# A change to a kernel

A Trainium2 kernel in Tile for eight cores. Each change is traced through the code before it is run; then its result is given, and at the end why.

## The inputs

From the reference program:

~~~python
D_MODEL = 2048
BATCH = 1
SEQ = 256
DEPTH = 2
CHUNK = 64
EPS = 1e-6
N_EVEN = (DEPTH + 1) // 2
N_ODD = DEPTH // 2
GMLP_BLOCK = 128
A_HEADS = 8
A_HEAD_DIM = D_MODEL // 2 // A_HEADS
D_A = A_HEADS * A_HEAD_DIM
POOL_WINDOWS = (2, 4, 8, 16)
B_GROUPS = len(POOL_WINDOWS)
B_GROUP_DIM = D_MODEL // 2 // B_GROUPS
D_B = B_GROUPS * B_GROUP_DIM
C_HEADS = 16
Q_LORA = 512
KV_LORA = 512
NOPE_DIM = 128
ROPE_DIM = 64
V_DIM = 128
ROPE_THETA = 10000.0
Q_BLOCK = 128
D_FF = -(-8 * D_MODEL // (3 * 256)) * 256
kernel_name = "hybrid_gmlp_pool_mla_stream_trunk"
_drawn_inputs = setup_float32
def setup_float32(seed: int = 0) -> dict:
    key = jax.random.key(0)
    ks = jax.random.split(key, 24)
    f32 = jnp.float32
    def w(k, shape, fan_in):
        return jax.random.normal(k, shape, f32) * (fan_in ** -0.5)
    def gain(k, shape):
        return 1.0 + 0.05 * jax.random.normal(k, shape, f32)
    return {
        'x': jax.random.normal(ks[0], (BATCH, SEQ, D_MODEL), f32),
        'g_mix': gain(ks[1], (DEPTH, D_MODEL)),
        'g_ffn': gain(ks[2], (DEPTH, D_MODEL)),
        'g_final': gain(ks[3], (D_MODEL,)),
        'w_in_ab': w(ks[4], (N_EVEN, D_MODEL, 2 * D_A + D_B), D_MODEL),
        'g_v': gain(ks[5], (N_EVEN, D_A)),
        'w_s': w(ks[6], (N_EVEN, A_HEADS, GMLP_BLOCK, GMLP_BLOCK), GMLP_BLOCK),
        'b_s': 1.0 + 0.1 * jax.random.normal(ks[7], (N_EVEN, A_HEADS, GMLP_BLOCK), f32),
        'w_pool': w(ks[8], (N_EVEN, B_GROUPS, B_GROUP_DIM, B_GROUP_DIM), B_GROUP_DIM),
        'pool_scale': 1.0 + 0.1 * jax.random.normal(ks[9], (N_EVEN, D_B), f32),
        'w_out_ab': w(ks[10], (N_EVEN, D_A + D_B, D_MODEL), D_A + D_B),
        'w_in_c': w(ks[11], (N_ODD, D_MODEL, Q_LORA + KV_LORA + ROPE_DIM), D_MODEL),
        'g_cq': gain(ks[12], (N_ODD, Q_LORA)),
        'g_ckv': gain(ks[13], (N_ODD, KV_LORA)),
        'w_uq': w(ks[14], (N_ODD, Q_LORA, C_HEADS * (NOPE_DIM + ROPE_DIM)), Q_LORA),
        'w_ukv': w(ks[15], (N_ODD, KV_LORA, C_HEADS * (NOPE_DIM + V_DIM)), KV_LORA),
        'w_out_c': w(ks[16], (N_ODD, C_HEADS * V_DIM, D_MODEL), C_HEADS * V_DIM),
        'w_gate': w(ks[17], (DEPTH, D_MODEL, D_FF), D_MODEL),
        'w_up': w(ks[18], (DEPTH, D_MODEL, D_FF), D_MODEL),
        'w_down': w(ks[19], (DEPTH, D_FF, D_MODEL), D_FF),
    }
def setup_float32(seed=0):
    import zlib
    import numpy as np
    out = dict(_drawn_inputs(seed))
    spreads = {}
    factors = {'g_v': 3.106, 'g_cq': 8.0, 'g_ckv': 6.845}
    for name, (base, spread) in spreads.items():
        noise = np.random.default_rng([zlib.crc32(name.encode()), seed]).standard_normal(out[name].shape)
        drawn = base * np.exp(spread * noise) if base else spread * noise
        out[name] = __import__('jax').numpy.asarray(drawn.astype(out[name].dtype))
    for name, factor in factors.items():
        out[name] = (out[name] * factor).astype(out[name].dtype)
    return out
def setup_inputs():
    return {k: jnp.asarray(v).astype(jnp.bfloat16) for k, v in setup_float32(0).items()}
~~~

## The kernel

This version passes the check below. Parts that the changes do not touch are left out, as marked.

~~~python
import numpy as np
from contextlib import ExitStack
from concourse import mybir
import concourse.bass as bass
from concourse.libnrt import PhysicalAddress, get_dma_mask_from_physical, logical_to_physical_core_id
BF = mybir.dt.bfloat16
HF = mybir.dt.float16
F32 = mybir.dt.float32
ALU = mybir.AluOpType
ACTF = mybir.ActivationFunctionType
AX = mybir.AxisListType
BACKLOG = 2.6
NSEM = 37
A8 = ("core_a", "core_b", "hbm")
GROUPS = [list(range(8))]
EPS = 1e-6
WINDOWS = (2, 4, 8, 16)
def input_shard_spec():
    return {
        "g_ffn": (None, A8),
        "g_final": (A8,),
        "g_v": (None, A8),
# ... lines 23 to 34 left out
def band_table():
    t = np.arange(256)
    out = np.zeros((4, 128, 384), np.float16)
    for g, win in enumerate(WINDOWS):
        b = np.zeros((256, 256), np.float32)
        for tt in t:
            cnt = min(tt + 1, win)
            b[max(0, tt - win + 1):tt + 1, tt] = 1.0 / cnt
            b[tt, tt] -= 1.0
        out[g, :, 0:256] = b[0:128, :]
        out[g, :, 256:384] = b[128:256, 128:256]
    return out
def rope_table():
    pos = np.arange(256, dtype=np.float32)
    inv = (10000.0 ** (-np.arange(0, 64, 2, dtype=np.float32) / 64)).astype(np.float32)
    ang = inv[:, None] * pos[None, :]
    c, s = np.cos(ang), np.sin(ang)
    cos = np.concatenate([c, c, c, c], 0)
    sin = np.concatenate([-s, s, -s, s], 0)
    key = np.stack([np.concatenate([c, c], 0).T.reshape(2, 128, 64), np.concatenate([-s, s], 0).T.reshape(2, 128, 64)], 2)
    key = key.transpose(1, 0, 2, 3).reshape(128, 256)
    return np.concatenate([cos, sin, key], 1).astype(np.float32)
def kernel(tc, ins, outs):
    nc = tc.nc
    out = outs[0]
    ET = mybir.EngineType
    es = ExitStack()
    with es:
        W = es.enter_context(tc.sbuf_pool(name="w", bufs=1))
        C = es.enter_context(tc.sbuf_pool(name="c", bufs=1))
        T = es.enter_context(tc.sbuf_pool(name="t", bufs=2))
        P = es.enter_context(tc.psum_pool(name="p", bufs=1))
        es.enter_context(tc.manual_schedule(engines={ET.PE, ET.SP, ET.Pool, ET.DVE, ET.Activation}))
        band_d = nc.inline_tensor(band_table().reshape(4 * 128, 384), name="bandtab")
        rope_d = nc.inline_tensor(rope_table(), name="ropetab")
        eye_d = nc.inline_tensor(np.eye(128, dtype=np.float32), name="eyetab")
        def gup(nm, dt=F32):
            return P.tile([128, 512 if dt == F32 else 1024], dt, name=nm, tag="gu", bufs=6)
        def sm(nm, dt=F32):
            return P.tile([128, 512 if dt == F32 else 1024], dt, name=nm, tag="sm", bufs=2)
        SYNC = mybir.DependencyInfo(mybir.DependencyClass.Sync, mybir.DependencyReason.DATA)
        queue = []
        def ld(o, i, cost, limit=BACKLOG, after=None):
            d = nc.sync.dma_start(out=o, in_=i)
            if after is not None:
                tc.add_manual_dep(d.ins, after.ins.name, SYNC)
            queue.append((d, cost))
            total = 0.0
            for prev, c in reversed(queue):
                total += c
                if total > limit:
                    if prev is not d:
                        tc.add_manual_dep(d.ins, prev.ins.name, SYNC)
                    break
            return d
        w8 = W.tile([128, 16, 256], BF, name="xinw", tag="w_oc")
        xin = w8[:].rearrange("p k n -> p (k n)").rearrange("p (b f) -> p b f", b=2)
        eye = C.tile([128, 128], F32, name="eye")
        eyeb = C.tile([128, 128], BF, name="eyeb")
        gm = C.tile([16, 128], BF, name="gm")
        gr = C.tile([16, 128], BF, name="gr")
        gf = C.tile([128, 32], F32, name="gf")
        nc.sync.dma_start(out=eye[:], in_=eye_d[:, :])
        nc.scalar.dma_start(out=gm[:], in_=ins["g_mix"][0].rearrange("(j p) -> j p", p=128))
        ld(xin[:, 0, :], ins["x"][0, 0:128, :], 1.45, 99)
        nc.scalar.dma_start(out=xin[:, 1, :], in_=ins["x"][0, 128:256, :])
        pid = nc.sync.partition_id()
        G_MIX1, G_FFN, G_V, G_POOL, G_C = 16, 18, 22, 23, 24
        s1 = W.tile([128, 24 * 512], BF, name="s1", tag="s1")
        w_in = s1[:, 0:8192].rearrange("p (k n) -> p k n", k=16)
        w_oab = s1[:, 8192:12288].rearrange("p (k n) -> p k n", k=16)
        winab = ins["w_in_ab"][0].rearrange("(k p) n -> p k n", p=128)
        for kk in range(0, 16, 8):
            ld(w_in[:, kk:kk + 8, 256:384], winab[:, kk:kk + 8, bass.ds(1024 + pid * 128, 128)], 1.46, 99)
        ws_in = C.tile([128, 128], BF, name="ws_in")
        nc.sync.dma_start(out=ws_in[:], in_=ins["w_s"][0, 0])
        for kk in range(0, 16, 8):
            ld(w_in[:, kk:kk + 8, 384:512], winab[:, kk:kk + 8, bass.ds(pid * 128, 128)], 1.46, 5.0)
        for kk in range(0, 16, 4):
            ld(w_in[:, kk:kk + 4, 0:256], winab[:, kk:kk + 4, bass.ds(2048 + (pid // 2) * 256, 256)], 0.8, 5.0)
        nc.sync.dma_start(out=gr[0:2, :], in_=ins["g_mix"][1, bass.ds(pid * 256, 256)].rearrange("(j p) -> j p", p=128))
        nc.sync.dma_start(out=gr[2:6, :], in_=ins["g_ffn"][:, :].rearrange("l (j p) -> (l j) p", p=128))
        nc.sync.dma_start(out=gr[6:7, :], in_=ins["g_v"][:, :])
        nc.sync.dma_start(out=gr[7:8, :], in_=ins["pool_scale"][:, :])
        nc.sync.dma_start(out=gr[8:12, :], in_=ins["g_cq"][0].rearrange("(k p) -> k p", p=128))
        nc.sync.dma_start(out=gr[12:16, :], in_=ins["g_ckv"][0].rearrange("(k p) -> k p", p=128))
        bsb = C.tile([128, 128], BF, name="bsb")
        nc.sync.dma_start(out=bsb[:], in_=ins["b_s"][0, 0:1, :].to_broadcast([128, 128]))
        band = C.tile([128, 384], HF, name="band")
        nc.sync.dma_start(out=band[:], in_=band_d[bass.ds((pid // 2) * 128, 128), :])
        wp = C.tile([128, 2, 128], BF, name="wp")
        nc.sync.dma_start(out=wp[:], in_=ins["w_pool"][0, 0].rearrange("(k p) n -> p k n", p=128))
        xown = C.tile([128, 2, 256], BF, name="xown")
        ld(xown[:], ins["x"][0, :, bass.ds(pid * 256, 256)].rearrange("(b p) f -> p b f", p=128), 0.3)
        oab4 = ins["w_out_ab"][0].rearrange("(k p) n -> p k n", p=128)
        for kk in (0, 4, 8, 12):
            ld(w_oab[:, kk:kk + 4, :], oab4[:, kk:kk + 4, :], 0.8)
        def load_gu(layer, after=None):
            wg = W.tile([128, 16, 704], BF, name=f"wg{layer}", tag="wg")
            wu = W.tile([128, 16, 704], BF, name=f"wu{layer}", tag="wu")
            g4 = ins["w_gate"][layer].rearrange("(k p) n -> p k n", p=128)
            u4 = ins["w_up"][layer].rearrange("(k p) n -> p k n", p=128)
            for kt in range(16):
                limit = 2.2 if layer == 1 and kt < 7 else BACKLOG
                ld(wg[:, kt, :], g4[:, kt, :], 0.55, limit, after=after if kt == 3 else None)
                ld(wu[:, kt, :], u4[:, kt, :], 0.55, limit)
            return wg, wu
        def load_wd(layer, wd):
            src = ins["w_down"][layer].rearrange("(r f) n -> r f n", r=8)
            def tail():
                for r in range(8):
                    ld(wd[16 * r:16 * r + 16, 0:4, :], src[r, 640:704, :].rearrange("(p q) n -> p q n", q=4), 0.1)
            tail()
            for i in range(5):
                for h in range(2):
                    ld(wd[:, 4 + 8 * i + 4 * h:8 + 8 * i + 4 * h, :], src[4 * h:4 * h + 4, 128 * i:128 * i + 128, :].rearrange("r p n -> p r n"), 0.8)
        wg0, wu0 = load_gu(0)
        wd0 = W.tile([128, 44, 256], BF, name="wd0")
        load_wd(0, wd0)
        w_c = W.tile([128, 16, 128], BF, name="w_c")
        w_kr = W.tile([128, 16, 64], BF, name="w_kr")
        winc = ins["w_in_c"][0].rearrange("(k p) n -> p k n", p=128)
        for kk in range(0, 16, 4):
            ld(w_c[:, kk:kk + 4, :], winc[:, kk:kk + 4, bass.ds(pid * 128, 128)], 0.75)
            ld(w_kr[:, kk:kk + 4, :], winc[:, kk:kk + 4, 1024:1088], 0.4)
        w_uq = W.tile([128, 4, 384], BF, name="w_uq")
        for kk in range(0, 4, 2):
            ld(w_uq[:, kk:kk + 2, :], ins["w_uq"][0].rearrange("(k p) n -> p k n", p=128)[:, kk:kk + 2, :], 0.6)
        w_ukv = W.tile([128, 4, 512], BF, name="w_ukv")
        for kk in range(0, 4, 2):
            ld(w_ukv[:, kk:kk + 2, :], ins["w_ukv"][0].rearrange("(k p) n -> p k n", p=128)[:, kk:kk + 2, :], 0.8)
        zero = C.tile([128, 256], BF, name="zero")
        nc.vector.memset(zero[:], 0.0)
        wcount = [0]
        def warm(n):
            wcount[0] += 1
            pw = sm(f"warm{wcount[0]}")
            for i in range(n):
                nc.tensor.matmul(pw[:, 0:256], zero[:, 0:128], zero[:], start=i == 0, stop=i == n - 1, skip_group_check=True)
        warm(16)
        nc.scalar.preload_act_table(ACTF.Sqrt)
        nc.vector.tensor_copy(eyeb[:], eye[:])
        pgr = sm("pgr", BF)
        nc.tensor.transpose(pgr[:, 0:16], gm[:], eyeb[0:16, 0:16])
        nc.vector.tensor_copy(gf[:, 0:16], pgr[:, 0:16])
        epst = C.tile([128, 1], F32, name="epst")
        nc.gpsimd.memset(epst[:], EPS)
        onesf = C.tile([128, 128], F32, name="onesf")
        nc.gpsimd.memset(onesf[:], 1.0)
        onesb = C.tile([128, 128], BF, name="onesb")
        nc.gpsimd.memset(onesb[:], 1.0)
        onesD = C.tile([128, 1], F32, name="onesD")
        nc.gpsimd.memset(onesD[:], 1.0 / 2048)
        SM2 = 192.0
        indc = C.tile([128, 2], F32, name="indc")
        nc.gpsimd.memset(indc[:], 0.0)
        nc.gpsimd.memset(indc[0:8, 1:2], 1.0 / 512)
        nc.gpsimd.memset(indc[0:4, 1:2], 0.0)
        nc.gpsimd.memset(indc[0:4, 0:1], SM2 / 512)
        indk = C.tile([128, 128], F32, name="indk")
        nc.gpsimd.memset(indk[:], 0.0)
        nc.gpsimd.memset(indk[0:8, :], 1.0 / 512)
        nc.gpsimd.memset(indk[0:4, :], 0.0)
        indx = C.tile([128, 130], F32, name="indx")
        nc.gpsimd.memset(indx[:], EPS / 2048)
        nc.gpsimd.memset(indx[:, 0:1], EPS * SM2 / 2048)
        eps2 = C.tile([128, 1], F32, name="eps2")
        nc.gpsimd.memset(eps2[:], EPS * EPS)
        epsq = C.tile([128, 2], F32, name="epsq")
        nc.gpsimd.memset(epsq[:], 0.0)
        nc.gpsimd.memset(epsq[:, 0:1], EPS * EPS * (SM2 - 1) / 128)
        negt = C.tile([128, 64], BF, name="negt")
        nc.gpsimd.memset(negt[:], 0.0)
        nc.gpsimd.memset(negt[0:1, :], -1.0e30)
        indm = C.tile([128, 128], BF, name="indm")
        nc.gpsimd.memset(indm[:], 0.0)
        nc.gpsimd.memset(indm[0:1, 0:64], 1.0)
        stats = []
        for i in range(2):
            st = C.tile([128, 2, 128], F32, name=f"stat{i}")
            nc.gpsimd.memset(st[:], 0.0)
            stats.append(st)
        stats = [stats[i % 2] for i in range(5)]
        qr = C.tile([128, 256], HF, name="qr")
        xa = [C.tile([128, 16, 128], HF, name=f"xa{b}") for b in range(2)]
        xb = [C.tile([128, 16, 128], HF, name=f"xb{b}", tag=f"xb{b}") for b in range(2)]
        act = [[C.tile([128, 8, 2, 128], HF, name=f"act{b}{i}") for i in range(2)] for b in range(2)]
        act4 = C.tile([128, 8, 256], HF, name="act4")
        at = C.tile([128, 4, 256], HF, name="at_tail")
        a8 = act[0][0][:].rearrange("p r j t -> p r (j t)")
        y8 = act[0][1][:].rearrange("p r j t -> p r (j t)")
        ob8 = act[1]
        cbuf = [act4[:, :, b * 128:b * 128 + 128] for b in range(2)]
        vst = C.tile([128, 8, 2], F32, name="vst")
        fst = [C.tile([128, 8, 1], F32, name=f"fst{b}") for b in range(2)]
        BK = lambda b: slice(b * 128, b * 128 + 128)
        cur = {}
        def open_cc(n, shared):
            cm = tc.collective(replica_groups=GROUPS, shared_outs=shared, sems=n)
            cur["cm"] = cm
            cur["cc"] = cm.__enter__()
            cur["i"] = 0
        def close_cc():
            cur["cm"].__exit__(None, None, None)
        def ag(dst, src, pat="R p f -> S p R f", **kw):
            cc = cur["cc"]
            s = cc.sems[cur["i"]]
            cur["i"] += 1
            n = cc.remote_dma_broadcast_einops(dst, src, remote_sem=s, repeat=pat, **kw)
            cc.wait_inc(s, n, acquire=[dst])
        STAT = "R p f -> S (R p) f"
        def send_points(pairs):
            cc = cur["cc"]
            sems = [cc.sems[cur["i"] + n] for n in range(len(pairs))]
            cur["i"] += len(pairs)
            for arm in tc.SwitchCoreId([ET.Pool], n=128):
                rank = arm.logical % 8
                base = arm.logical - rank
                engines, peers = 0xffff, []
                for r in range(8):
                    ph = logical_to_physical_core_id(base + r)
                    engines &= get_dma_mask_from_physical(arm.pa.phys, ph)
                    peers.append(PhysicalAddress.from_phys(ph))
                inc = 8 * bin(engines).count("1")
                for sem, (dst, src) in zip(sems, pairs):
                    dsts = [bass.Dst(dst[:, rank, :], rid=pa.rid, pnc=pa.pnc, write_sem=sem.sem) for pa in peers]
                    cc.remote_dma_fused([bass.RemoteDMATransfer(dma_engine_mask=engines, srcs=[bass.Src(src)], dsts=dsts)])
            def wait():
                for sem, (dst, src) in zip(sems, pairs):
                    cc.wait_inc(sem, inc, acquire=[dst])
            return wait
        def mm(o, l, r, st, sp):
            nc.tensor.matmul(o, l, r, start=st, stop=sp, skip_group_check=True)
        def rsqrt(o, ms, scale=1.0):
            nc.scalar.activation(o, ms, ACTF.Sqrt, bias=epst[:, 0:1], scale=scale)
            nc.vector.reciprocal(o, o)
        def rsqrt_ln(o, ms, bias=None):
            nc.scalar.activation(o, ms, ACTF.Ln, bias=epst[:, 0:1] if bias is None else bias)
            nc.scalar.activation(o, o, ACTF.Exp, scale=-0.5)
        def send_stat(sqs, stat, b, nm):
            ps = sm("ss_" + nm)
            for j, s in enumerate(sqs):
                mm(ps[:, 0:128], onesb[:], s, j == 0, j == len(sqs) - 1)
            row = T.tile([1, 128], F32, name="row_" + nm, tag="row")
            nc.vector.tensor_copy(row[:], ps[0:1, 0:128])
            ag(stat[0:8, b, :], row[:], STAT)
        def diag_row(cols, nm):
            n = len(cols)
            pr = sm("row_" + nm)
            for b, col in enumerate(cols):
                dg = T.tile([128, 128], F32, name=f"dg_{nm}{b}", tag="dg", bufs=2)
                nc.vector.tensor_scalar_mul(dg[:], eye[:], col)
                mm(pr[:, BK(b)], onesf[:], dg[:], b == 0, b == n - 1)
            rs = C.tile([128, n * 128], F32, name="rsr_" + nm, tag=f"rsr{n}", bufs=4 // n)
            nc.scalar.copy(rs[:], pr[:, 0:n * 128])
            return rs
        def stat_col(stat, b, nm):
            ps = sm("col_" + nm)
            mm(ps[:, 0:1], stat[:, b, :], onesD[:], True, True)
            rc = C.tile([128, 1], F32, name="rc_" + nm)
            return ps, rc
        open_cc(NSEM, [t[:] for t in (*xa, *xb, at, *act[0], *act[1], act4, vst, *fst, stats[0], stats[1])])
        xss = C.tile([128, 2], F32, name="xss")
        sqx = W.tile([128, 2048], BF, name="sqx", tag="wmix")
        for b in range(2):
            if b == 0:
                nc.scalar.activation(sqx[:], xin[:, b, :], ACTF.Square, accum_out=xss[:, b:b + 1])
            for q in range(2):
                ptx = gup(f"ptx{b}{q}", BF)
                for k in range(8):
                    kt = 8 * q + k
                    nc.tensor.transpose(ptx[:, BK(k)], xin[:, b, kt * 128:kt * 128 + 128], eyeb[:])
                if b == 1 and q == 1:
                    for k in range(8):
                        nc.scalar.activation(xa[b][:, 8 + k, :], ptx[:, BK(k)], ACTF.Copy, scale=gf[:, 8 + k:9 + k])
                    continue
                for k in range(0, 8, 4):
                    kt = 8 * q + k
                    nc.vector.tensor_mul(xa[b][:, kt:kt + 4, :], ptx[:, k * 128:k * 128 + 512].rearrange("p (k t) -> p k t", k=4), gf[:, kt:kt + 4].unsqueeze(2).to_broadcast([128, 4, 128]))
        nc.scalar.activation(sqx[:], xin[:, 1, :], ACTF.Square, accum_out=xss[:, 1:2])
        rsc = C.tile([128, 2], F32, name="rsc")
        rsqrt(rsc[:], xss[:], 1.0 / 2048)
        pv_ = gup("pvv")
        for b in range(2):
            for kt in range(16):
                mm(pv_[:, BK(b)], xa[b][:, kt, :], w_in[:, kt, 256:384], b == 0 and kt == 0, kt == 15)
        vt = C.tile([128, 2, 128], F32, name="vt", tag="sB")
        vh_ = C.tile([128, 2, 128], HF, name="vh_")
        vss = C.tile([128, 2], F32, name="vss")
        vsq = C.tile([128, 2, 128], F32, name="vsq", tag="sE")
        for b in range(2):
            nc.scalar.activation(vt[:, b, :], pv_[:, BK(b)], ACTF.Gelu_apprx_tanh, scale=rsc[:, b:b + 1])
            nc.scalar.activation(vsq[:, b, :], vt[:, b, :], ACTF.Square, accum_out=vss[:, b:b + 1])
        ag(vst[:], vss[:])
        pu = gup("pu")
        for b in range(2):
            for kt in range(16):
                mm(pu[:, BK(b)], w_in[:, kt, 384:512], xa[b][:, kt, :], b == 0 and kt == 0, kt == 15)
        rsr = diag_row([rsc[:, 0:1], rsc[:, 1:2]], "0")
        u1 = C.tile([128, 256], F32, name="u1", tag="sC")
        ut = C.tile([128, 256], F32, name="ut", tag="sD")
        nc.vector.tensor_mul(u1[:], pu[:, 0:256], rsr[:])
        nc.scalar.activation(ut[:], u1[:], ACTF.Gelu_apprx_tanh)
        pws = sm("wst", BF)
        nc.tensor.transpose(pws[:, 0:128], ws_in[:], eyeb[:])
        wst = C.tile([128, 128], BF, name="wst")
        nc.vector.tensor_copy(wst[:], pws[:, 0:128])
        nc.vector.memset(wst[64:128, 0:64], 0.0)
        pz = [gup(f"pz{b}") for b in range(2)]
        zt = C.tile([128, 2, 256], HF, name="zt", tag="sG")
        def zmm(b):
            for kt in range(16):
                mm(pz[b][:, 0:256], xa[b][:, kt, :], w_in[:, kt, 0:256], kt == 0, kt == 15)
        zmm(0)
        vs2 = C.tile([128, 2], F32, name="vs2")
        rsv = C.tile([128, 2], F32, name="rsv")
        nc.vector.reduce_sum(vs2[:], vst[:].rearrange("p r b -> p b r"), axis=AX.X)
        rsqrt(rsv[:], vs2[:], 1.0 / 1024)
        pmix = gup("pmix")
        for b in range(2):
            nc.vector.tensor_scalar_mul(vh_[:, b, :], vt[:, b, :], rsv[:, b:b + 1])
            mm(pmix[:, BK(b)], vh_[:, b, :], wst[:], b == 0, True)
        pgr2 = sm("pgr2", BF)
        nc.tensor.transpose(pgr2[:, 0:16], gr[:], eyeb[0:16, 0:16])
        nc.vector.tensor_copy(gf[:, 16:32], pgr2[:, 0:16])
        ptr = sm("xtr", BF)
        res = C.tile([128, 2, 256], F32, name="res0", tag="res", bufs=2)
        resg = C.tile([128, 2, 256], F32, name="resg0", tag="resg", bufs=2)
# ... lines 363 to 365 left out
        nc.scalar.copy(res[:].rearrange("p j t -> p (j t)"), ptr[:, 0:512])
        nc.vector.tensor_scalar_mul(zt[:, 0, :], pz[0][:, 0:256], rsc[:, 0:1])
        mg = C.tile([128, 2, 128], F32, name="mg", tag="sE")
        atile = C.tile([128, 256], HF, name="atile")
        nc.vector.scalar_tensor_tensor(mg[:], pmix[:, 0:256].rearrange("p (b t) -> p b t", b=2), gf[:, G_V:G_V + 1], bsb[:].unsqueeze(1).to_broadcast([128, 2, 128]), ALU.mult, ALU.add)
        nc.vector.tensor_mul(atile[:], mg[:].rearrange("p b t -> p (b t)"), ut[:])
        ag(a8, atile[:])
        for j in range(2):
            nc.gpsimd.tensor_scalar_mul(resg[:, j, :], res[:, j, :], gf[:, G_FFN + j:G_FFN + j + 1])
        zmm(1)
        nc.vector.tensor_scalar_mul(zt[:, 1, :], pz[1][:, 0:256], rsc[:, 1:2])
        pd = [gup(f"pd{c}") for c in range(2)]
        dt_ = C.tile([128, 2, 256], HF, name="dt", tag="sH")
# ... lines 379 to 383 left out
        py = gup("py")
        for c in range(2):
            mm(py[:, 0:256], wp[:, c, :], dt_[:, c, :], c == 0, c == 1)
        yt = C.tile([128, 256], HF, name="yt")
        nc.vector.tensor_scalar_mul(yt[:], py[:, 0:256], gf[:, G_POOL:G_POOL + 1])
        ag(y8, yt[:])
        state = {"res": res, "resg": resg}
        def project(late, early, gcol, gnext, dst, nm, mid=None):
            pm = [gup(f"pm{nm}{b}") for b in range(2)]
            res_o, resg_o = state["res"], state["resg"]
            res_n = C.tile([128, 2, 256], F32, name="res" + nm, tag="res", bufs=2)
            resg_n = C.tile([128, 2, 256], F32, name="resg" + nm, tag="resg", bufs=2)
            for b in range(2):
                for n, (w, r) in enumerate(early):
                    for j in range(2):
                        mm(pm[b][:, BK(j)], w[:, BK(j)], r(b), n == 0 and j == 0, False)
            sqs = []
            for b in range(2):
                for n, (w, r) in enumerate(late(b)):
                    if b == 1 and n == 20 and mid is not None:
                        mid(sqs)
                    for j in range(2):
                        mm(pm[b][:, BK(j)], w[:, BK(j)], r(b), n == 0 and j == 0 and not early, n == len(late(b)) - 1)
                pj = pm[b][:, 0:256].rearrange("p (j t) -> p j t", j=2)
                xg = T.tile([128, 2, 128], HF, name=f"xg_{nm}{b}", tag="xg")
                for j in range(2):
                    nc.vector.scalar_tensor_tensor(xg[:, j, :], pj[:, j, :], gf[:, gcol + j:gcol + j + 1], resg_o[:, j, BK(b)], ALU.mult, ALU.add)
                ag(dst[b][:].rearrange("p (r j) t -> p r (j t)", j=2), xg[:].rearrange("p j t -> p (j t)"))
                nc.vector.tensor_add(res_n[:, :, BK(b)], pj, res_o[:, :, BK(b)])
                sq = T.tile([128, 2, 128], BF, name=f"sq_{nm}{b}", tag="sq", bufs=4)
                nc.scalar.activation(sq[:], res_n[:, :, BK(b)], ACTF.Square)
                sqs.append([sq[:, j, :] for j in range(2)])
            def lazy():
                for j in range(2):
                    nc.gpsimd.tensor_scalar_mul(resg_n[:, j, :], res_n[:, j, :], gf[:, gnext + j:gnext + j + 1])
            state["res"], state["resg"], state["lazy"] = res_n, resg_n, lazy
            return sqs
        sq1 = project(lambda b: [(w_oab[:, 8 + r, :], lambda b, r=r: y8[:, r, BK(b)]) for r in range(8)],
                      [(w_oab[:, r, :], lambda b, r=r: a8[:, r, BK(b)]) for r in range(8)], G_FFN, G_MIX1, xb, "1")
        SPLIT = 10
        def ffn_up(layer, wg, wu, x2, sqs, stat, nm):
            wmix = W.tile([128, 16, 128], BF, name=f"wmix{layer}", tag="wmix")
            ps = [[gup(f"pg{nm}{b}{i}") for i in range(3)] for b in range(2)]
            def mixcopy(k0, k1):
                nc.vector.tensor_copy(wmix[:, k0:k1, 0:64], wg[:, k0:k1, 640:704])
                nc.vector.tensor_copy(wmix[:, k0:k1, 64:128], wu[:, k0:k1, 640:704])
            def pairmm(b, i, kt):
                o = (i % 2) * 256
                p = ps[b][i // 2]
                x = x2[b][:, kt, :]
                mm(p[:, o:o + 128], wg[:, kt, i * 128:i * 128 + 128], x, kt == 0 and i % 2 == 0, kt == 15)
                mm(p[:, o + 128:o + 256], wu[:, kt, i * 128:i * 128 + 128], x, False, kt == 15)
            def mixmm(b, kt):
                mm(ps[b][2][:, 256:384], wmix[:, kt, :], x2[b][:, kt, :], False, kt == 15)
            def bank(b, i):
                for kt in range(SPLIT, 16):
                    pairmm(b, 2 * i, kt)
                    if i < 2:
                        pairmm(b, 2 * i + 1, kt)
                    else:
                        mixmm(b, kt)
            def finish(b, i, rs):
                p = ps[b][i][:].rearrange("p (a t) -> p a t", a=4)
                tg = T.tile([128, 2, 2, 128], HF, name=f"tg{nm}{b}{i}", tag="tg", bufs=2)
                nc.vector.tensor_mul(tg[:].rearrange("p i g t -> p (i g) t"), p, rs[:].unsqueeze(1).to_broadcast([128, 4, 128]))
                sg = T.tile([128, 2, 128], HF, name=f"sg{nm}{b}{i}", tag="sg", bufs=2)
                nc.scalar.activation(sg[:], tg[:, :, 0, :], ACTF.Silu)
                ta = T.tile([128, 2, 128], HF, name=f"a{nm}{b}{i}", tag="a", bufs=3)
# ... lines 452 to 457 left out
            def finish_last(rss):
                tm = T.tile([128, 2, 3, 128], HF, name=f"tm{nm}", tag="tm", bufs=1)
# ... lines 460 to 462 left out
                sg = T.tile([128, 2, 128], HF, name=f"sgl{nm}", tag="sg", bufs=2)
                nc.scalar.activation(sg[:], tm[:, :, 0, :], ACTF.Silu)
                ta = T.tile([128, 2, 128], HF, name=f"al{nm}", tag="a", bufs=3)
# ... lines 466 to 468 left out
                uu = T.tile([64, 2, 128], HF, name=f"uu{nm}", tag="uu", bufs=1)
                nc.scalar.copy(uu[:], tm[64:128, :, 2, :])
                sgt = T.tile([64, 2, 128], HF, name=f"sgt{nm}", tag="sgt", bufs=1)
                nc.scalar.activation(sgt[:], tm[0:64, :, 2, :], ACTF.Silu)
                tt = T.tile([64, 2, 128], HF, name=f"ta{nm}", tag="ta", bufs=1)
# ... lines 474 to 477 left out
            def some(b, k0, k1):
                for kt in range(k0, k1):
                    for i in range(5):
                        pairmm(b, i, kt)
            def norm(b):
                pcol, rc = stat_col(stat, b, f"{nm}{b}")
                (rsqrt if layer == 0 else rsqrt_ln)(rc[:], pcol[:, 0:1])
                cols.append(rc[:])
# ... lines 486 to 505 left out
            for b, i in ((0, 0), (0, 1), (0, 2), (1, 2), (1, 0), (1, 1)):
                bank(b, i)
                if i < 2:
                    finish(b, i, rss[b])
                    if layer == 0 and (b, i) == (0, 1):
                        waits.append(send_points(points))
                elif b == 1:
                    finish_last(rss)
            for w in waits:
                w()
        ffn_up(0, wg0, wu0, xb, sq1, stats[1], "f0")
        nc.scalar.preload_act_table_set("natural_log_exp_and_others")
        def act_tiles(b):
            p01 = [(4 + 8 * (2 * i + e) + r, act[b][i][:, r, e, :]) for i in range(2) for r in range(8) for e in range(2)]
            p4 = [(36 + r, act4[:, r, BK(b)]) for r in range(8)] + [(q, at[:, q, BK(b)]) for q in range(4)]
            return p01 + p4 if b == 0 else p4 + p01
        gsel = C.tile([128, 1], F32, name="gsel")
        vpid = nc.vector.partition_id()
        nc.vector.tensor_copy(gsel[:], gf[:, bass.ds(vpid + G_C, 1)])
        eyeh = C.tile([128, 128], HF, name="eyeh")
        nc.vector.tensor_copy(eyeh[:], eye[:])
        sq2 = project(lambda b: [(wd0[:, kt, :], lambda b, r=r: r) for kt, r in act_tiles(b)], [], G_MIX1, G_FFN + 2, xa, "2",
                      mid=lambda sqs: send_stat(sqs[0], stats[2], 0, "20"))
        w_qq = W.tile([128, 2, 4, 2, 64], BF, name="w_qq", tag="wmix")
        w_qr, w_qs = w_qq[:, 0], w_qq[:, 1]
        uqh = w_uq[:].rearrange("p k (h n) -> p k h n", h=2)
        def prep_rope_weights():
            nc.vector.tensor_copy(w_qr, uqh[:, :, :, 128:192])
            nc.scalar.copy(w_qs[:, :, :, 0:32], uqh[:, :, :, 160:192])
            nc.scalar.copy(w_qs[:, :, :, 32:64], uqh[:, :, :, 128:160])
        ropet = C.tile([128, 2, 256], F32, name="ropet")
        ropek = C.tile([128, 2, 2, 64], F32, name="ropek")
        gfin = C.tile([128, 256], BF, name="gfin")
        pck = [gup(f"pck{b}") for b in range(2)]
        sqc = []
        rc2 = C.tile([128, 2], F32, name="rc2")
        def latent(b):
            for kt in range(16):
                mm(pck[b][:, 0:128], w_c[:, kt, :], xa[b][:, kt, :], kt == 0, kt == 15)
            ctb = T.tile([128, 128], HF, name=f"ctb{b}", tag="ctb")
            nc.vector.tensor_scalar_mul(ctb[:], pck[b][:, 0:128], gsel[:, 0:1])
            ag(cbuf[b], ctb[:])
            sq = T.tile([128, 128], BF, name=f"sqc{b}", tag="sqc")
            nc.scalar.activation(sq[:], pck[b][:, 0:128], ACTF.Square)
            sqc.append(sq)
        def rope_key(b):
            for kt in range(16):
                mm(pck[b][:, 128:192], xa[b][:, kt, :], w_kr[:, kt, :], False, kt == 15)
        def stream_stat():
            pm2 = sm("col_2")
            for b in range(2):
                mm(pm2[:, b:b + 1], stats[2][:, b, :], onesD[:], b == 0, b == 1)
            rsqrt_ln(rc2[:], pm2[:, 0:2])
        pqk = [gup(f"pqk{b}") for b in range(2)]
        prv = [gup(f"prv{b}") for b in range(2)]
        qn = C.tile([128, 2, 256], HF, name="qn")
        kn = C.tile([128, 2, 256], HF, name="kn")
        kr = C.tile([128, 256], HF, name="kr")
        vb = C.tile([128, 2, 256], HF, name="vb")
        rsn = C.tile([128, 2, 130], F32, name="rsn")
        def up_q(b):
            c = cbuf[b]
            for h in range(2):
                for k in range(4):
                    mm(pqk[b][:, 256 * h:256 * h + 128], w_uq[:, k, 192 * h:192 * h + 128], c[:, k, :], k == 0 and h == 0, k == 3)
                for k in range(4):
                    mm(pqk[b][:, 256 * h + 128:256 * h + 256], w_ukv[:, k, 256 * h:256 * h + 128], c[:, 4 + k, :], False, k == 3)
        def up_rv(b):
            c = cbuf[b]
            for k in range(4):
                mm(prv[b][:, 0:128], w_qr[:, k].rearrange("p h n -> p (h n)"), c[:, k, :], k == 0, k == 3)
            for k in range(4):
                mm(prv[b][:, 128:256], w_qs[:, k].rearrange("p h n -> p (h n)"), c[:, k, :], False, k == 3)
            for k in range(4):
                vv = w_ukv[:, k, :].rearrange("p (h n) -> p h n", h=2)[:, :, 128:256]
                mm(prv[b][:, 256:512], c[:, 4 + k, :], vv, False, k == 3)
        def up_stats(b):
            pms = sm(f"pms{b}")
            sl, sx = stats[3][:, b, :], stats[2][:, b, :]
            mm(pms[:, 0:2], sl, indc[:], True, False)
            mm(pms[:, 0:2], sx, indx[:, 0:2], False, False)
            mm(pms[:, 0:2], onesf[:], epsq[:], False, True)
            mm(pms[:, 2:130], indk[:], sl, False, False)
            mm(pms[:, 2:130], indx[:, 2:130], sx, False, True)
            rsqrt_ln(rsn[:, b, :], pms[:, 0:130], eps2[:, 0:1])
        khs = [None, None]
        def key_rot(b):
            kk = T.tile([128, 3, 64], F32, name=f"kk{b}", tag="tm", bufs=1)
            kh = khs[b] = T.tile([128, 2, 64], HF, name=f"kh{b}", tag="kh", bufs=2)
            p, rc = pck[b][:, 128:192], rc2[:, b:b + 1]
            nc.vector.scalar_tensor_tensor(kk[:, 0, :], p, rc, ropek[:, b, 0, :], ALU.mult, ALU.mult)
            nc.vector.scalar_tensor_tensor(kk[:, 1, 0:32], p[:, 32:64], rc, ropek[:, b, 1, 0:32], ALU.mult, ALU.mult)
            nc.vector.scalar_tensor_tensor(kk[:, 1, 32:64], p[:, 0:32], rc, ropek[:, b, 1, 32:64], ALU.mult, ALU.mult)
            nc.vector.tensor_add(kh[:], kk[:, 0:1, :].to_broadcast([128, 2, 64]), kk[:, 1:2, :].to_broadcast([128, 2, 64]))
        def key_turn():
            pkt = sm("pkt", HF)
            for b in range(2):
                nc.tensor.transpose(pkt[:, BK(b)], khs[b][:].rearrange("p a d -> p (a d)"), eyeh[:])
            nc.scalar.copy(kr[:], pkt[:, 0:256])
        def q_evac(b):
            q4 = pqk[b][:].rearrange("p (h a t) -> p h a t", h=2, a=2)
            nc.scalar.copy(qn[:, :, BK(b)], q4[:, :, 0, :])
            q12 = T.tile([128, 2, 128], F32, name=f"q12{b}", tag="q12", bufs=1)
            nc.vector.tensor_mul(q12[:], prv[b][:, 0:256].rearrange("p (a t) -> p a t", a=2), ropet[:, :, BK(b)])
            nc.vector.tensor_add(qr[:, BK(b)], q12[:, 0, :], q12[:, 1, :])
            nc.scalar.activation(vb[:, b, :], prv[b][:, 256:512], ACTF.Copy, scale=rsn[:, b, 1:2])
        def k_evac(b):
            q4 = pqk[b][:].rearrange("p (h a t) -> p h a t", h=2, a=2)
            nc.vector.tensor_mul(kn[:, :, BK(b)], q4[:, :, 1, :], rsn[:, b, 2:130].unsqueeze(1).to_broadcast([128, 2, 128]))
        mx = C.tile([128, 2, 2], F32, name="mx")
        nm_ = C.tile([128, 2, 2], F32, name="nmx")
        ssum = C.tile([128, 2, 2], F32, name="ssum")
        rinv = C.tile([128, 2, 2], F32, name="rinv")
        pSs = [None, None]
        def scores(b):
            nk = 128 * (b + 1)
            pSs[b] = [gup(f"pS{b}{h}") for h in range(2)]
            for h in range(2):
                pS = pSs[b][h]
                mm(pS[:, 0:nk], qn[:, h, BK(b)], kn[:, h, 0:nk], True, False)
                mm(pS[:, 0:nk], qr[64 * h:64 * h + 64, BK(b)], kr[64 * h:64 * h + 64, 0:nk], False, False)
                mm(pS[:, nk - 64:nk], indm[:], negt[:], False, True)
        pts_, pt_ = [None, None], [None, None]
        def softmax_a(b):
            nk = 128 * (b + 1)
            s = [p[:, 0:nk] for p in pSs[b]]
            pt = pt_[b] = T.tile([128, 2, nk], HF, name=f"pt{b}", tag="tg", bufs=2)
            for h in range(2):
                nc.vector.reduce_max(mx[:, b, h:h + 1], s[h], axis=AX.X)
                nc.vector.tensor_scalar(nm_[:, b, h:h + 1], mx[:, b, h:h + 1], rsn[:, b, 0:1], -1.0, ALU.mult, ALU.mult)
                nc.scalar.activation(pt[:, h, :], s[h], ACTF.Exp, bias=nm_[:, b, h:h + 1], scale=rsn[:, b, 0:1], accum_out=ssum[:, b, h:h + 1])
        def softmax_b(b):
            nb = b + 1
            pts = pts_[b] = T.tile([128, 2, nb, 128], HF, name=f"pts{b}", tag="tg", bufs=2)
            for h in range(2):
                nc.vector.reciprocal(rinv[:, b, h:h + 1], ssum[:, b, h:h + 1])
                dg = T.tile([128, 128], HF, name=f"dgp{b}{h}", tag="dgp")
                nc.vector.tensor_scalar_mul(dg[:], eyeh[:], rinv[:, b, h:h + 1])
                pT = sm(f"pT{b}{h}")
                for k in range(nb):
                    mm(pT[:, BK(k)], pt_[b][:, h, BK(k)], dg[:], k == 0, True)
                src = pT[:, 0:nb * 128]
                if h == 0:
                    nc.scalar.copy(pts[:, h].rearrange("p k t -> p (k t)"), src)
                else:
                    nc.vector.tensor_copy(pts[:, h].rearrange("p k t -> p (k t)"), src)
        def attend_b(b):
            po = gup(f"po{b}")
            for h in range(2):
                for k in range(b + 1):
                    mm(po[:, BK(h)], vb[:, k, BK(h)], pts_[b][:, h, k, :], h == 0 and k == 0, k == b)
            ob = T.tile([128, 256], HF, name=f"ob{b}", tag="ob")
            nc.vector.tensor_copy(ob[:], po[:, 0:256])
            ag(ob8[b][:].rearrange("p r h t -> p r (h t)"), ob[:])
        latent(0)
        rope_key(0)
        prep_rope_weights()
        warm(4)
        send_stat(sq2[1], stats[2], 1, "21")
        send_stat([sqc[0][:]], stats[3], 0, "c0")
        latent(1)
        rope_key(1)
        send_stat([sqc[1][:]], stats[3], 1, "c1")
        c1_sent = cur["cc"].last_trigger
        w_oc = W.tile([128, 16, 256], BF, name="w_oc", tag="w_oc")
        ld(ropet[:].rearrange("p a t -> p (a t)"), rope_d[:, 0:512], 0.8, after=c1_sent)
        ld(ropek[:].rearrange("p b a d -> p (b a d)"), rope_d[:, 512:768], 0.4)
        ld(gfin[:], ins["g_final"][:].unsqueeze(0).to_broadcast([128, 256]), 0.2)
        oc4 = ins["w_out_c"][0].rearrange("(k p) n -> p k n", p=128)
        for kk in range(0, 16, 4):
            ld(w_oc[:, kk:kk + 4, :], oc4[:, kk:kk + 4, :], 0.8)
        state["lazy"]()
        stream_stat()
        up_stats(0)
# ... lines 680 to 696 left out
        attend_b(0)
        warm(4)
        softmax_b(1)
        attend_b(1)
        warm(16)
        wg1, wu1 = load_gu(1, cur["cc"].last_trigger)
        s1b = W.tile([128, 24 * 512], BF, name="s1b", tag="s1")
        wd1 = s1b[:, 0:44 * 256].rearrange("p (k n) -> p k n", k=44)
        load_wd(1, wd1)
        sq3 = project(lambda b: [(w_oc[:, 2 * r + h, :], lambda b, r=r, h=h: ob8[b][:, r, h, :]) for r in range(8) for h in range(2)],
                      [], G_FFN + 2, None, xb, "3")
        ffn_up(1, wg1, wu1, xb, sq3, stats[4], "f1")
        nc.scalar.preload_act_table_set("natural_log_exp_and_others")
        pf = [gup(f"pf{b}") for b in range(2)]
        for b in range(2):
            for j in range(2):
                mm(pf[b][:, BK(j)], state["res"][:, j, BK(b)], eye[:], j == 0, False)
            for n, (kt, r) in enumerate(act_tiles(b)):
                mm(pf[b][:, 0:256], r, wd1[:, kt, :], False, n == 43)
            xo = T.tile([128, 256], HF, name=f"xo{b}", tag="xg")
            fss = C.tile([128, 1], F32, name=f"fss{b}")
            fsq = T.tile([128, 256], F32, name=f"fsq{b}", tag="q12", bufs=1)
            nc.scalar.activation(fsq[:], pf[b][:, 0:256], ACTF.Square, accum_out=fss[:])
            ag(fst[b][:], fss[:])
            nc.vector.tensor_mul(xo[:], pf[b][:, 0:256], gfin[:])
            ag(xa[b][:].rearrange("p (r j) t -> p r (j t)", j=2), xo[:])
            frs = C.tile([128, 1], F32, name=f"frs{b}")
# ... lines 724 to 726 left out
            yo = C.tile([128, 2048], BF, name=f"yo{b}", tag=f"xb{b}")
# ... lines 728 to 736 left out
~~~

## The check

Each version is built for the chip and then run in the instruction-level simulator with its race detector on. The run must end, and the outputs must be finite and agree with the reference within bounds. A version can fail by a data race, a semaphore race, a deadlock, NaN or inf, wrong values, a read of memory that it has not written, or a refusal by the build. The simulator fills memory that was never written with NaN and refuses most reads of bytes that still belong to an earlier tile. Tile gives a tile its slot at its first write; tiles of one tag take their slots in the order in which the code first writes them, while other ready work may be reordered; a deadlock over slots is found when the kernel is built.

## Change 1, to the kernel above

~~~diff
--- before.py
+++ after.py
@@ -88,6 +88,8 @@
                     break
             return d
         w8 = W.tile([128, 16, 256], BF, name="xinw", tag="w_oc")
+        xtw = W.tile([128, 2, 16, 128], HF, name="xtw", tag="wd0")
+        xt = [xtw[:, b] for b in range(2)]
         xin = w8[:].rearrange("p k n -> p (k n)").rearrange("p (b f) -> p b f", b=2)
         eye = C.tile([128, 128], F32, name="eye")
         eyeb = C.tile([128, 128], BF, name="eyeb")
@@ -136,7 +138,7 @@
             u4 = ins["w_up"][layer].rearrange("(k p) n -> p k n", p=128)
             for kt in range(16):
                 limit = 2.2 if layer == 1 and kt < 7 else BACKLOG
-                ld(wg[:, kt, :], g4[:, kt, :], 0.55, limit, after=after if kt == 3 else None)
+                ld(wg[:, kt, :], g4[:, kt, :], 0.55, limit, after=after if kt == 5 else None)
                 ld(wu[:, kt, :], u4[:, kt, :], 0.55, limit)
             return wg, wu
         def load_wd(layer, wd):
@@ -149,20 +151,6 @@
                 for h in range(2):
                     ld(wd[:, 4 + 8 * i + 4 * h:8 + 8 * i + 4 * h, :], src[4 * h:4 * h + 4, 128 * i:128 * i + 128, :].rearrange("r p n -> p r n"), 0.8)
         wg0, wu0 = load_gu(0)
-        wd0 = W.tile([128, 44, 256], BF, name="wd0")
-        load_wd(0, wd0)
-        w_c = W.tile([128, 16, 128], BF, name="w_c")
-        w_kr = W.tile([128, 16, 64], BF, name="w_kr")
-        winc = ins["w_in_c"][0].rearrange("(k p) n -> p k n", p=128)
-        for kk in range(0, 16, 4):
-            ld(w_c[:, kk:kk + 4, :], winc[:, kk:kk + 4, bass.ds(pid * 128, 128)], 0.75)
-            ld(w_kr[:, kk:kk + 4, :], winc[:, kk:kk + 4, 1024:1088], 0.4)
-        w_uq = W.tile([128, 4, 384], BF, name="w_uq")
-        for kk in range(0, 4, 2):
-            ld(w_uq[:, kk:kk + 2, :], ins["w_uq"][0].rearrange("(k p) n -> p k n", p=128)[:, kk:kk + 2, :], 0.6)
-        w_ukv = W.tile([128, 4, 512], BF, name="w_ukv")
-        for kk in range(0, 4, 2):
-            ld(w_ukv[:, kk:kk + 2, :], ins["w_ukv"][0].rearrange("(k p) n -> p k n", p=128)[:, kk:kk + 2, :], 0.8)
         zero = C.tile([128, 256], BF, name="zero")
         nc.vector.memset(zero[:], 0.0)
         wcount = [0]
@@ -177,6 +165,34 @@
         pgr = sm("pgr", BF)
         nc.tensor.transpose(pgr[:, 0:16], gm[:], eyeb[0:16, 0:16])
         nc.vector.tensor_copy(gf[:, 0:16], pgr[:, 0:16])
+        stats = []
+        for i in range(2):
+            st = C.tile([128, 2, 128], F32, name=f"stat{i}")
+            nc.gpsimd.memset(st[:], 0.0)
+            stats.append(st)
+        stats = [stats[i % 2] for i in range(5)]
+        qr = C.tile([128, 256], HF, name="qr")
+        xa = [C.tile([128, 16, 128], HF, name=f"xa{b}") for b in range(2)]
+        xb = [C.tile([128, 16, 128], HF, name=f"xb{b}", tag=f"xb{b}") for b in range(2)]
+        act = [[C.tile([128, 8, 2, 128], HF, name=f"act{b}{i}") for i in range(2)] for b in range(2)]
+        act4 = C.tile([128, 8, 256], HF, name="act4")
+        at = C.tile([128, 4, 256], HF, name="at_tail")
+        a8 = act[0][0][:].rearrange("p r j t -> p r (j t)")
+        y8 = act[0][1][:].rearrange("p r j t -> p r (j t)")
+        ob8 = act[1]
+        cbuf = [act4[:, :, b * 128:b * 128 + 128] for b in range(2)]
+        vst = C.tile([128, 8, 2], F32, name="vst")
+        fst = [C.tile([128, 8, 1], F32, name=f"fst{b}") for b in range(2)]
+        BK = lambda b: slice(b * 128, b * 128 + 128)
+        cur = {}
+        def open_cc(n, shared):
+            cm = tc.collective(replica_groups=GROUPS, shared_outs=shared, sems=n)
+            cur["cm"] = cm
+            cur["cc"] = cm.__enter__()
+            cur["i"] = 0
+        def close_cc():
+            cur["cm"].__exit__(None, None, None)
+        open_cc(NSEM, [t[:] for t in (*xa, *xb, at, *act[0], *act[1], act4, vst, *fst, stats[0], stats[1])])
         epst = C.tile([128, 1], F32, name="epst")
         nc.gpsimd.memset(epst[:], EPS)
         onesf = C.tile([128, 128], F32, name="onesf")
@@ -209,33 +225,6 @@
         indm = C.tile([128, 128], BF, name="indm")
         nc.gpsimd.memset(indm[:], 0.0)
         nc.gpsimd.memset(indm[0:1, 0:64], 1.0)
-        stats = []
-        for i in range(2):
-            st = C.tile([128, 2, 128], F32, name=f"stat{i}")
-            nc.gpsimd.memset(st[:], 0.0)
-            stats.append(st)
-        stats = [stats[i % 2] for i in range(5)]
-        qr = C.tile([128, 256], HF, name="qr")
-        xa = [C.tile([128, 16, 128], HF, name=f"xa{b}") for b in range(2)]
-        xb = [C.tile([128, 16, 128], HF, name=f"xb{b}", tag=f"xb{b}") for b in range(2)]
-        act = [[C.tile([128, 8, 2, 128], HF, name=f"act{b}{i}") for i in range(2)] for b in range(2)]
-        act4 = C.tile([128, 8, 256], HF, name="act4")
-        at = C.tile([128, 4, 256], HF, name="at_tail")
-        a8 = act[0][0][:].rearrange("p r j t -> p r (j t)")
-        y8 = act[0][1][:].rearrange("p r j t -> p r (j t)")
-        ob8 = act[1]
-        cbuf = [act4[:, :, b * 128:b * 128 + 128] for b in range(2)]
-        vst = C.tile([128, 8, 2], F32, name="vst")
-        fst = [C.tile([128, 8, 1], F32, name=f"fst{b}") for b in range(2)]
-        BK = lambda b: slice(b * 128, b * 128 + 128)
-        cur = {}
-        def open_cc(n, shared):
-            cm = tc.collective(replica_groups=GROUPS, shared_outs=shared, sems=n)
-            cur["cm"] = cm
-            cur["cc"] = cm.__enter__()
-            cur["i"] = 0
-        def close_cc():
-            cur["cm"].__exit__(None, None, None)
         def ag(dst, src, pat="R p f -> S p R f", **kw):
             cc = cur["cc"]
             s = cc.sems[cur["i"]]
@@ -293,7 +282,6 @@
             mm(ps[:, 0:1], stat[:, b, :], onesD[:], True, True)
             rc = C.tile([128, 1], F32, name="rc_" + nm)
             return ps, rc
-        open_cc(NSEM, [t[:] for t in (*xa, *xb, at, *act[0], *act[1], act4, vst, *fst, stats[0], stats[1])])
         xss = C.tile([128, 2], F32, name="xss")
         sqx = W.tile([128, 2048], BF, name="sqx", tag="wmix")
         for b in range(2):
@@ -305,19 +293,18 @@
                     kt = 8 * q + k
                     nc.tensor.transpose(ptx[:, BK(k)], xin[:, b, kt * 128:kt * 128 + 128], eyeb[:])
                 if b == 1 and q == 1:
-                    for k in range(8):
-                        nc.scalar.activation(xa[b][:, 8 + k, :], ptx[:, BK(k)], ACTF.Copy, scale=gf[:, 8 + k:9 + k])
-                    continue
-                for k in range(0, 8, 4):
+                    for k in range(4, 8):
+                        nc.scalar.activation(xt[b][:, 8 + k, :], ptx[:, BK(k)], ACTF.Copy, scale=gf[:, 8 + k:9 + k])
+                for k in range(0, 4 if b == 1 and q == 1 else 8, 4):
                     kt = 8 * q + k
-                    nc.vector.tensor_mul(xa[b][:, kt:kt + 4, :], ptx[:, k * 128:k * 128 + 512].rearrange("p (k t) -> p k t", k=4), gf[:, kt:kt + 4].unsqueeze(2).to_broadcast([128, 4, 128]))
+                    nc.vector.tensor_mul(xt[b][:, kt:kt + 4, :], ptx[:, k * 128:k * 128 + 512].rearrange("p (k t) -> p k t", k=4), gf[:, kt:kt + 4].unsqueeze(2).to_broadcast([128, 4, 128]))
         nc.scalar.activation(sqx[:], xin[:, 1, :], ACTF.Square, accum_out=xss[:, 1:2])
         rsc = C.tile([128, 2], F32, name="rsc")
         rsqrt(rsc[:], xss[:], 1.0 / 2048)
         pv_ = gup("pvv")
         for b in range(2):
             for kt in range(16):
-                mm(pv_[:, BK(b)], xa[b][:, kt, :], w_in[:, kt, 256:384], b == 0 and kt == 0, kt == 15)
+                mm(pv_[:, BK(b)], xt[b][:, kt, :], w_in[:, kt, 256:384], b == 0 and kt == 0, kt == 15)
         vt = C.tile([128, 2, 128], F32, name="vt", tag="sB")
         vh_ = C.tile([128, 2, 128], HF, name="vh_")
         vss = C.tile([128, 2], F32, name="vss")
@@ -329,7 +316,7 @@
         pu = gup("pu")
         for b in range(2):
             for kt in range(16):
-                mm(pu[:, BK(b)], w_in[:, kt, 384:512], xa[b][:, kt, :], b == 0 and kt == 0, kt == 15)
+                mm(pu[:, BK(b)], w_in[:, kt, 384:512], xt[b][:, kt, :], b == 0 and kt == 0, kt == 15)
         rsr = diag_row([rsc[:, 0:1], rsc[:, 1:2]], "0")
         u1 = C.tile([128, 256], F32, name="u1", tag="sC")
         ut = C.tile([128, 256], F32, name="ut", tag="sD")
@@ -344,7 +331,7 @@
         zt = C.tile([128, 2, 256], HF, name="zt", tag="sG")
         def zmm(b):
             for kt in range(16):
-                mm(pz[b][:, 0:256], xa[b][:, kt, :], w_in[:, kt, 0:256], kt == 0, kt == 15)
+                mm(pz[b][:, 0:256], xt[b][:, kt, :], w_in[:, kt, 0:256], kt == 0, kt == 15)
         zmm(0)
         vs2 = C.tile([128, 2], F32, name="vs2")
         rsv = C.tile([128, 2], F32, name="rsv")
@@ -387,6 +374,26 @@
         yt = C.tile([128, 256], HF, name="yt")
         nc.vector.tensor_scalar_mul(yt[:], py[:, 0:256], gf[:, G_POOL:G_POOL + 1])
         ag(y8, yt[:])
+        wd0 = W.tile([128, 44, 256], BF, name="wd0", tag="wd0")
+        load_wd(0, wd0)
+        w_c = W.tile([128, 16, 128], BF, name="w_c")
+        w_kr = W.tile([128, 16, 64], BF, name="w_kr")
+        winc = ins["w_in_c"][0].rearrange("(k p) n -> p k n", p=128)
+        for kk in range(0, 16, 4):
+            ld(w_c[:, kk:kk + 4, :], winc[:, kk:kk + 4, bass.ds(pid * 128, 128)], 0.75)
+            ld(w_kr[:, kk:kk + 4, :], winc[:, kk:kk + 4, 1024:1088], 0.4)
+        w_uq = W.tile([128, 4, 384], BF, name="w_uq")
+        for kk in range(0, 4, 2):
+            ld(w_uq[:, kk:kk + 2, :], ins["w_uq"][0].rearrange("(k p) n -> p k n", p=128)[:, kk:kk + 2, :], 0.6)
+        w_ukv = W.tile([128, 4, 512], BF, name="w_ukv")
+        for kk in range(0, 4, 2):
+            ld(w_ukv[:, kk:kk + 2, :], ins["w_ukv"][0].rearrange("(k p) n -> p k n", p=128)[:, kk:kk + 2, :], 0.8)
+        ropet = C.tile([128, 2, 256], F32, name="ropet")
+        ropek = C.tile([128, 2, 2, 64], F32, name="ropek")
+        gfin = C.tile([128, 256], BF, name="gfin")
+        ld(ropek[:].rearrange("p b a d -> p (b a d)"), rope_d[:, 512:768], 0.4)
+        ld(ropet[:].rearrange("p a t -> p (a t)"), rope_d[:, 0:512], 0.8)
+        ld(gfin[:], ins["g_final"][:].unsqueeze(0).to_broadcast([128, 256]), 0.2)
         state = {"res": res, "resg": resg}
         def project(late, early, gcol, gnext, dst, nm, mid=None):
             pm = [gup(f"pm{nm}{b}") for b in range(2)]
@@ -533,9 +540,6 @@
             nc.vector.tensor_copy(w_qr, uqh[:, :, :, 128:192])
             nc.scalar.copy(w_qs[:, :, :, 0:32], uqh[:, :, :, 160:192])
             nc.scalar.copy(w_qs[:, :, :, 32:64], uqh[:, :, :, 128:160])
-        ropet = C.tile([128, 2, 256], F32, name="ropet")
-        ropek = C.tile([128, 2, 2, 64], F32, name="ropek")
-        gfin = C.tile([128, 256], BF, name="gfin")
         pck = [gup(f"pck{b}") for b in range(2)]
         sqc = []
         rc2 = C.tile([128, 2], F32, name="rc2")
@@ -668,12 +672,9 @@
         send_stat([sqc[1][:]], stats[3], 1, "c1")
         c1_sent = cur["cc"].last_trigger
         w_oc = W.tile([128, 16, 256], BF, name="w_oc", tag="w_oc")
-        ld(ropet[:].rearrange("p a t -> p (a t)"), rope_d[:, 0:512], 0.8, after=c1_sent)
-        ld(ropek[:].rearrange("p b a d -> p (b a d)"), rope_d[:, 512:768], 0.4)
-        ld(gfin[:], ins["g_final"][:].unsqueeze(0).to_broadcast([128, 256]), 0.2)
         oc4 = ins["w_out_c"][0].rearrange("(k p) n -> p k n", p=128)
         for kk in range(0, 16, 4):
-            ld(w_oc[:, kk:kk + 4, :], oc4[:, kk:kk + 4, :], 0.8)
+            ld(w_oc[:, kk:kk + 4, :], oc4[:, kk:kk + 4, :], 0.8, after=c1_sent if kk == 0 else None)
         state["lazy"]()
         stream_stat()
         up_stats(0)
@@ -698,7 +699,7 @@
         warm(4)
         softmax_b(1)
         attend_b(1)
-        warm(16)
+        warm(6)
         wg1, wu1 = load_gu(1, cur["cc"].last_trigger)
         s1b = W.tile([128, 24 * 512], BF, name="s1b", tag="s1")
         wd1 = s1b[:, 0:44 * 256].rearrange("p (k n) -> p k n", k=44)
~~~

### Trace

1. The diff, in order.
 - `xtw` [128,2,16,128] HF in pool `W`, tag `wd0`, with views `xt[0]` and `xt[1]`.
 - `load_gu`: the `after` dependency moves from kt 3 to kt 5.
 - The `wd0`, `w_c`, `w_kr`, `w_uq` and `w_ukv` loads leave the place after `load_gu(0)`.
 - `stats` with memsets, `qr`, `xa`, `xb`, `act`, `act4`, `at`, `vst`, `fst`, `BK`, `cur` and `open_cc` move up, and the collective opens before the `epst` memset.
 - The old copies and the old `open_cc` call go.
 - Evacuation of `ptx` writes `xt`; for b=1, q=1 the work is split between ACT and DVE.
 - The v, u and z matmuls read `xt`.
 - After `ag(y8, yt[:])` the weight loads return, `wd0` gets its explicit tag, and `ropek`, `ropet`, `gfin` load there.
 - The old allocations and loads of those three go; `after=c1_sent` moves to the first `w_oc` load.
 - `warm(16)` becomes `warm(6)`.

2. Tag `wd0`: sizes. `xtw` holds 2·16·128 = 4096 elements, 8192 bytes per partition. `wd0` holds 44·256 = 11264 elements, 22528 bytes. One slot, `bufs=1`, takes the larger, so the slot keeps its old size and SBUF does not grow. HF and BF are both two bytes wide. `xtw[:, b]` leaves [128,16,128], the shape that `xt[b][:, kt, :]` indexes; `w_qq[:, 0]` uses the same form.

3. Can the `wd0` loads overwrite `xt` while matmuls read it? First write of `xtw` is the DVE `tensor_mul` for b=0, q=0; first write of `wd0` is `tail()` in `load_wd(0, wd0)`, later in the code. The last reader of `xt` is `zmm(1)` on PE, which is written before `ag(y8, yt[:])` and so before the load. As one slot serves both, the first `wd0` DMA must wait for release of `xtw`, which depends on every accessor, `zmm(1)` included. Order holds, and every access to `xt` precedes that point in the code.

4. Does that wait close a cycle on the SP queue? SP blocks at `tail()` until `zmm(1)` is done. `zmm(1)` needs `xt`, `w_in[:, :, 0:256]` and a `gu` slot. The `w_in` loads stand on SP before `load_gu(0)`, so they are already issued. The chain to `zmm(1)` also uses `ws_in`, `gr`, `bsb`, `xown`, all earlier on SP. The sends `ag(vst[:], vss[:])` and `ag(a8, atile[:])` need only inputs loaded earlier. Had the block stayed after `load_gu(0)`, `wd0` would have preceded `xtw` in the tag; having moved, it does not. `band` and `wp` are earlier on SP too. No SP instruction behind the block is needed by `zmm(1)`. On every core the same holds, so peers that must send `vst` also get there.

5. Is every `xt` chunk written before it is read? For b=0: q=0 gives k=0 and 4, kt 0–3 and 4–7; q=1 gives kt 8–11 and 12–15. For b=1, q=0 the same, kt 0–7. For b=1, q=1 ACT runs k=4..7, writing 8+k = 12..15 from `ptx[:, BK(k)]`, columns 512..1023. The removed `continue` lets DVE run `range(0, 4, 4)`, k=0, kt 8–11, columns 0..511. Sixteen chunks, none twice. The gain columns `gf[:, 8 + k:9 + k]` are 12..15 and `gf[:, 8:12]`, both within the copy of `pgr[:, 0:16]`.

6. ACT and DVE now both read one `ptx`. [128,1024] BF is 2048 bytes, one PSUM bank, so do they collide? The Trainium skill's PSUM page says two engines on one bank and quadrant at once is an error, reads against reads included. Under Tile, the bank tracker serializes any same-bank pair of two engines within one tensor. The pair lies in one tile, so the DVE read starts after the four ACT reads, and the collision does not arise. Reading PSUM as bf16 is legal for both engines, and the outputs are in SBUF.

7. `xa` loses its local use: who writes it before its next reader? `project(..., xa, "2")` does `ag(dst[b]...)` into all eight r by two j chunks, and `latent` reads `xa[b][:, kt, :]` after the `wait_inc` with `acquire=[dst]`. Formerly remote writes had to follow the local `zmm` reads; now nothing local precedes them. The final `ag(xa[b]...)` of the output stage is unchanged.

8. The earlier opening: does it name buffers not ready? Its list is `xa, xb, at, act, act4, vst, fst, stats`. All are defined above the call. The `stats` memsets stand before it, as they did, so zeroing still precedes any peer's write; `stat_col` relies on rows 8..127 being zero. The memsets left after the call are of `epst`, `indc` and others, none a shared buffer. Helper `ag` is defined later, before its first call. `NSEM` use is unchanged: no send was added or removed, so indices stay as they were.

9. Names and moved reads. `wd0` is read in project 2's lambda, `w_uq` in `uqh`, `w_c` in `latent`: all after the new assignment. `ropek` is first read in `key_rot`, `ropet` in `q_evac`, `gfin` in the final loop; each load stands earlier and has its own storage, so dropping `after=c1_sent` removes pacing only. `w_oc` shares its slot with `xinw`, whose readers are the transposes and Squares; the slot release orders that without the c1 dependency, which still sits at kk=0.

10. `load_gu(1, ...)`: pairs kt 0..4 are now issued before the trigger wait. They write the `wg`/`wu` slots of layer 0, whose readers are `ffn_up(0)`, including `mixcopy`; the slot release covers them. The trigger belongs to `attend_b(1)`, written earlier; its inputs `vb`, `pts` need no load from layer 1, so kt 5 waits on work that can finish. With `warm(6)`, start is i==0 and stop i==5; the `sm` tile count is the same.

11. Pacing through `queue`: `ld` adds dependencies on earlier DMAs only, walking backwards, so the moved loads after the gate and up weights still wait on older entries. No forward edge appears.

12. No fault was found. The riskiest access is the `wd0` DMA over `xtw`, closed by `zmm(1)` coming before `load_wd(0, wd0)` in the code with all accessors released first; next is the shared `ptx` bank, closed by serialization within a tile. The forecast is that the version will pass.

Verdict before the run: it passes the check (chance of passing: 85 in 100).

### Result

The version passed the check.

## Why change 1 passed

A near version deadlocked:

~~~text
concourse.bass_interp.DeadlockException: Deadlock detected!
Tile xtw_109 (needed by I-346, InstActivation from kernel.py::317) is waiting for a slot of tag 'wd0' of pool 'w' (bufs=1); all of that tag's slots are held by wd0_184.
If the tiles on a line above must be live at the same time, raise bufs= for their tag or give some of them another tag.
Core 0, ins I-314, InstTensorTensor from kernel.py::320 deadlocked waiting for instruction I-313, InstTensorTensor from kernel.py::320 to start in instruction I-314
Core 0, ins I-324, InstTensorTensor from kernel.py::320 deadlocked waiting for instruction I-314, InstTensorTensor from kernel.py::320 to start in instruction I-324
[cut]
~~~

From that version to this one:

~~~diff
--- before.py
+++ after.py
@@ -152,24 +152,4 @@
                     ld(wd[:, 4 + 8 * i + 4 * h:8 + 8 * i + 4 * h, :], src[4 * h:4 * h + 4, 128 * i:128 * i + 128, :].rearrange("r p n -> p r n"), 0.8)
         wg0, wu0 = load_gu(0)
-        wd0 = W.tile([128, 44, 256], BF, name="wd0", tag="wd0")
-        load_wd(0, wd0)
-        w_c = W.tile([128, 16, 128], BF, name="w_c")
-        w_kr = W.tile([128, 16, 64], BF, name="w_kr")
-        winc = ins["w_in_c"][0].rearrange("(k p) n -> p k n", p=128)
-        for kk in range(0, 16, 4):
-            ld(w_c[:, kk:kk + 4, :], winc[:, kk:kk + 4, bass.ds(pid * 128, 128)], 0.75)
-            ld(w_kr[:, kk:kk + 4, :], winc[:, kk:kk + 4, 1024:1088], 0.4)
-        w_uq = W.tile([128, 4, 384], BF, name="w_uq")
-        for kk in range(0, 4, 2):
-            ld(w_uq[:, kk:kk + 2, :], ins["w_uq"][0].rearrange("(k p) n -> p k n", p=128)[:, kk:kk + 2, :], 0.6)
-        w_ukv = W.tile([128, 4, 512], BF, name="w_ukv")
-        for kk in range(0, 4, 2):
-            ld(w_ukv[:, kk:kk + 2, :], ins["w_ukv"][0].rearrange("(k p) n -> p k n", p=128)[:, kk:kk + 2, :], 0.8)
-        ropet = C.tile([128, 2, 256], F32, name="ropet")
-        ropek = C.tile([128, 2, 2, 64], F32, name="ropek")
-        gfin = C.tile([128, 256], BF, name="gfin")
-        ld(ropek[:].rearrange("p b a d -> p (b a d)"), rope_d[:, 512:768], 0.4)
-        ld(ropet[:].rearrange("p a t -> p (a t)"), rope_d[:, 0:512], 0.8)
-        ld(gfin[:], ins["g_final"][:].unsqueeze(0).to_broadcast([128, 256]), 0.2)
         zero = C.tile([128, 256], BF, name="zero")
         nc.vector.memset(zero[:], 0.0)
@@ -395,4 +375,24 @@
         nc.vector.tensor_scalar_mul(yt[:], py[:, 0:256], gf[:, G_POOL:G_POOL + 1])
         ag(y8, yt[:])
+        wd0 = W.tile([128, 44, 256], BF, name="wd0", tag="wd0")
+        load_wd(0, wd0)
+        w_c = W.tile([128, 16, 128], BF, name="w_c")
+        w_kr = W.tile([128, 16, 64], BF, name="w_kr")
+        winc = ins["w_in_c"][0].rearrange("(k p) n -> p k n", p=128)
+        for kk in range(0, 16, 4):
+            ld(w_c[:, kk:kk + 4, :], winc[:, kk:kk + 4, bass.ds(pid * 128, 128)], 0.75)
+            ld(w_kr[:, kk:kk + 4, :], winc[:, kk:kk + 4, 1024:1088], 0.4)
+        w_uq = W.tile([128, 4, 384], BF, name="w_uq")
+        for kk in range(0, 4, 2):
+            ld(w_uq[:, kk:kk + 2, :], ins["w_uq"][0].rearrange("(k p) n -> p k n", p=128)[:, kk:kk + 2, :], 0.6)
+        w_ukv = W.tile([128, 4, 512], BF, name="w_ukv")
+        for kk in range(0, 4, 2):
+            ld(w_ukv[:, kk:kk + 2, :], ins["w_ukv"][0].rearrange("(k p) n -> p k n", p=128)[:, kk:kk + 2, :], 0.8)
+        ropet = C.tile([128, 2, 256], F32, name="ropet")
+        ropek = C.tile([128, 2, 2, 64], F32, name="ropek")
+        gfin = C.tile([128, 256], BF, name="gfin")
+        ld(ropek[:].rearrange("p b a d -> p (b a d)"), rope_d[:, 512:768], 0.4)
+        ld(ropet[:].rearrange("p a t -> p (a t)"), rope_d[:, 0:512], 0.8)
+        ld(gfin[:], ins["g_final"][:].unsqueeze(0).to_broadcast([128, 256]), 0.2)
         state = {"res": res, "resg": resg}
         def project(late, early, gcol, gnext, dst, nm, mid=None):
~~~

`xtw` and `wd0` share the single slot of tag `wd0`, and Tile gives the slot at first write, in the order in which the code writes the tiles. So the first write of `xt` must stand before the first `load_wd(0, wd0)` DMA, and no access to `xt` may need `wd0` or anything queued behind that DMA. In this version it does: the evacuations write `xt`, `zmm(1)` is its last reader, and `load_wd(0, wd0)` comes only after `ag(y8, yt[:])`. The slot is released after `zmm(1)`, and nothing that `zmm(1)` needs is loaded behind that point.

The near version kept `wd0 = W.tile([128, 44, 256], BF, name="wd0", tag="wd0")` and its load straight after `wg0, wu0 = load_gu(0)`. There `wd0` was written first and took the slot. The message says so: "Tile xtw_109 ... is waiting for a slot of tag 'wd0'", "all of that tag's slots are held by wd0_184". The slot frees only after the second `project` call, which reads `wd0` and descends from `xt` through v, u and z. So `xt` waits for its own descendants. Declaring `xtw` earlier did not help, because the `tile()` call takes no slot.

The deciding rule is the stated Tile rule on first writes, confirmed by the message.

The trace in hindsight. The forecast was right. Steps 3 and 4 decided it: the slot order, then that nothing `zmm(1)` needs sits behind the gated loads; step 4 even names the near version's order.

Step 10 is right about the gate: it sits on the `wg` load of kt 5, after five whole pairs; the `ld` pacing may add waits on earlier loads.

Step 7's peer order (sends into `xa` with no local reader before them) and step 8's memsets are settled by the race detector's silence in the simulator. Step 6 rests on the rule that Tile serializes two engines on one bank within a tensor; no run on the chip is shown. Step 12 marks only some of the left-out lines: lines 680 to 696, 724 to 726 and 728 to 736 are missing from its list.

To carry over. When a new tile borrows the `bufs=1` tag of a weight buffer whose readers descend from that tile, check that its first write stands in the code before the first write of that buffer, and that nothing its accesses need is queued behind that write, wherever the `tile()` calls stand.
